# A change to a kernel

A Trainium2 kernel in raw Bass. Each change is traced through the code before it is run; then its result is given, and at the end why.

## The inputs

From the reference program:

~~~python
D_MODEL = 2048
BATCH = 1
SEQ = 512
DEPTH = 2
CHUNK = 64
Q_BLOCK = 2 * CHUNK
N_A = (DEPTH + 1) // 2
N_B = DEPTH - N_A
D_RNN = 5 * D_MODEL // 4
LRU_BLOCKS = 10
LRU_BW = D_RNN // LRU_BLOCKS
CONV_W = 4
LRU_C = 8.0
N_HEADS = 16
HEAD_DIM = 128
D_ATTN = N_HEADS * HEAD_DIM
EPS = 1e-6
kernel_name = "hawk_stickbreak_yoco_trunk"
_drawn_inputs = setup_inputs
def setup_inputs(seed: int = 0) -> dict:
    key = jax.random.key(seed)
    ks = jax.random.split(key, 20)
    def nrm(k, shape, scale):
        return jax.random.normal(k, shape, jnp.float32) * scale
    x = nrm(ks[0], (BATCH, SEQ, D_MODEL), 1.0)
    a_norm = 1.0 + nrm(ks[1], (N_A, D_MODEL), 0.01)
    a_w_in = nrm(ks[2], (N_A, D_MODEL, 2 * D_RNN), D_MODEL ** -0.5)
    a_conv_w = nrm(ks[3], (N_A, CONV_W, D_RNN), CONV_W ** -0.5)
    a_conv_b = nrm(ks[4], (N_A, D_RNN), 0.01)
    a_w_r = nrm(ks[5], (N_A, LRU_BLOCKS, LRU_BW, LRU_BW), LRU_BW ** -0.5)
    a_b_r = nrm(ks[6], (N_A, D_RNN), 0.01)
    a_w_i = nrm(ks[7], (N_A, LRU_BLOCKS, LRU_BW, LRU_BW), LRU_BW ** -0.5)
    a_b_i = nrm(ks[8], (N_A, D_RNN), 0.01)
    u = jax.random.uniform(ks[9], (N_A, D_RNN), jnp.float32, minval=0.9, maxval=0.999)
    a_root = u ** (1.0 / LRU_C)
    a_lambda = jnp.log(a_root) - jnp.log1p(-a_root)
    a_w_out = nrm(ks[10], (N_A, D_RNN, D_MODEL), D_RNN ** -0.5)
    kv_norm = 1.0 + nrm(ks[11], (D_MODEL,), 0.01)
    w_kv = nrm(ks[12], (D_MODEL, 2 * D_ATTN), D_MODEL ** -0.5)
    b_norm = 1.0 + nrm(ks[13], (N_B, D_MODEL), 0.01)
    b_w_in = nrm(ks[14], (N_B, D_MODEL, 2 * D_ATTN), D_MODEL ** -0.5)
    b_w_out = nrm(ks[15], (N_B, D_ATTN, D_MODEL), D_ATTN ** -0.5)
    final_norm = 1.0 + nrm(ks[16], (D_MODEL,), 0.01)
    return {
        "x": x, "a_norm": a_norm, "a_w_in": a_w_in, "a_conv_w": a_conv_w,
        "a_conv_b": a_conv_b, "a_w_r": a_w_r, "a_b_r": a_b_r, "a_w_i": a_w_i,
        "a_b_i": a_b_i, "a_lambda": a_lambda, "a_w_out": a_w_out,
        "kv_norm": kv_norm, "w_kv": w_kv, "b_norm": b_norm, "b_w_in": b_w_in,
        "b_w_out": b_w_out, "final_norm": final_norm,
    }
def setup_inputs(seed=0):
    import zlib
    import numpy as np
    out = dict(_drawn_inputs(seed))
    spreads = {}
    factors = {'a_norm': 8.0,
     'a_b_r': 8.0,
     'a_b_i': 8.0,
     'kv_norm': 8.0,
     'b_norm': 8.0,
     'final_norm': 5.808}
    for name, (base, spread) in spreads.items():
        noise = np.random.default_rng([zlib.crc32(name.encode()), seed]).standard_normal(out[name].shape)
        drawn = base * np.exp(spread * noise) if base else spread * noise
        out[name] = __import__('jax').numpy.asarray(drawn.astype(out[name].dtype))
    for name, factor in factors.items():
        out[name] = (out[name] * factor).astype(out[name].dtype)
    return out
~~~

## The kernel

This version passes the check below. Parts that the changes do not touch are left out, as marked.

~~~python
from contextlib import ExitStack
import concourse.bass as bass
from concourse import mybir
F32 = mybir.dt.float32
F32R = mybir.dt.float32r
ACT = mybir.ActivationFunctionType
ALU = mybir.AluOpType
AX = mybir.AxisListType
P = 128
S = 512
D = 2048
R = 2560
KD = D // P
KR = R // P
TT = S // P
HEADS = 16
PAIRS = HEADS // 2
BLOCKS = 10
TAPS = 4
EPS = 1e-6
LRU_C = 8.0
SCALE = float(P) ** -0.5
MASKED = -1e30
RING = 4
AHEAD = 12
LOOK = AHEAD - RING
TURN = 10
N1, N2, N3, N4 = 36, 20, 32, 64
B1, B2, B3 = BLOCKS // 2, KD // 4, PAIRS
U1 = 0
U2 = U1 + N1 * B1
U3 = U2 + N2 * B2
U4 = U3 + N3 * B3
UEND = U4 + N4
C_CONV, C_CB, C_BR, C_BI, C_LAM, C_GA, C_GKV, C_GB = 0, 80, 100, 120, 140, 160, 176, 192
NC = 208
NORM_ROWS, A_ROWS, B_ROWS = (C_GA, 48), (0, 120), (C_BI, 40)
X_CHUNKS = (0, 2, 4, 8, 12, 16)
FULL_GROUPS, U_HALF, U_LAST = 3, 48, 56
Z_AT = {3: (4, 0), 2: (5, 0), 0: (5, 384), 1: (6, 0)}
WT_AT = {0: (4, 0), 1: (5, 0), 3: (5, 384), 2: (6, 0)}
W_OFF = {0: 0, 1: 128, 2: 384, 3: 768}
K_OFF = {0: 0, 1: 129, 2: 386, 3: 771}
WT_OFF = {0: 0, 1: 512, 3: 896, 2: 1024}
BANK_COLS = ((4, 0, 512), (5, 512, 512), (6, 1024, 256))
I_ORDER = (3, 2, 0, 1)
LOG1P_TERMS = (1 / 17, 1 / 15, 1 / 13, 1 / 11, 1 / 9, 1 / 7, 1 / 5, 1 / 3)
def build(nc, x, a_norm, a_w_in, a_conv_w, a_conv_b, a_w_r, a_b_r, a_w_i, a_b_i, a_lambda, a_w_out,
          kv_norm, w_kv, b_norm, b_w_in, b_w_out, final_norm, out):
    with ExitStack() as ctx:
        def sb(name, shape, dt=F32, scope=ctx):
            return scope.enter_context(nc.sbuf_tensor(name, shape, dt))
        def sem(name):
            return ctx.enter_context(nc.semaphore(name))
        stage = sb("stage", [P, RING, 512])
# ... lines 56 to 60 left out
        ident = sb("ident", [P, P])
# ... lines 62 to 66 left out
        ss = sb("ss", [P, TT])
        diag = sb("diag", [P, TT, P])
        rs_tok = sb("rs_tok", [P, TT])
        small = sb("small", [P, 3, TT])
        ss5 = sb("ss5", [P, TT, 5])
# ... lines 72 to 82 left out
                xc_hi = sb("xc_hi", [P, 2, S], F32R, mem1)
                xc_lo = sb("xc_lo", [P, 2, S], F32R, mem1)
                gate = sb("gate", [P, 2, S], F32, mem1)
                rbuf = sb("rbuf", [P, 2, S], F32, mem1)
                tbuf = sb("tbuf", [P, 2, S], F32, mem1)
                abuf = sb("abuf", [P, 2, S], F32, mem1)
            with ExitStack() as mem2:
                x1 = sb("x1", [P, 2, S], F32, mem2)
                sq = sb("sq", [P, 2, S], F32, mem2)
                acc = sb("acc", [P, S], F32, mem2)
        with ExitStack() as mem34:
            o_hi = sb("o_hi", [P, HEADS, S], F32R, mem34)
            o_lo = sb("o_lo", [P, HEADS, S], F32R, mem34)
            x1_f = sb("x1_f", [P, 4, S], F32, mem34)
            with ExitStack() as mem3:
                ident_r = sb("ident_r", [P, P], F32R, mem3)
                mask_r = sb("mask_r", [P, P], F32R, mem3)
                mask_f = sb("mask_f", [P, P], F32, mem3)
                q_hi = sb("q_hi", [P, 2, S], F32R, mem3)
                q_lo = sb("q_lo", [P, 2, S], F32R, mem3)
                k_hi = sb("k_hi", [P, 2, S], F32R, mem3)
                k_lo = sb("k_lo", [P, 2, S], F32R, mem3)
                v_hi = sb("v_hi", [P, TT, 2 * P], F32R, mem3)
                v_lo = sb("v_lo", [P, TT, 2 * P], F32R, mem3)
                sg = sb("sg", [P, 2, S], F32, mem3)
                kf = sb("kf", [P, 2, S], F32, mem3)
                keep = sb("keep", [P, 1284], F32, mem3)
                wgt = sb("wgt", [P, 1280], F32, mem3)
                wt_hi = sb("wt_hi", [P, 1280], F32R, mem3)
                wt_lo = sb("wt_lo", [P, 1280], F32R, mem3)
            with ExitStack() as mem4:
                x2 = sb("x2", [P, TT, D], F32, mem4)
# ... lines 115 to 118 left out
        ps = [ctx.enter_context(nc.psum_tensor(f"ps{b}", [P, S], F32)) for b in range(8)]
# ... lines 120 to 125 left out
        lo_ready = sem("lo_ready")
        w_used = sem("w_used")
        id_made = sem("id_made")
        mask_made = sem("mask_made")
        rows_turned = sem("rows_turned")
        table_ready = sem("table_ready")
# ... lines 132 to 188 left out
        tile_done = sem("tile_done")
        x2_taken = sem("x2_taken")
        x2_sq = sem("x2_sq")
# ... lines 192 to 195 left out
        def f(ap):
            return ap.bitcast(F32)
        def gain_column(phase, j):
            if phase == 1:
                return C_GA + 2 * (j % 18 % 8) if j % 18 < 16 else None
            if phase == 3:
                return (C_GB if j // 8 < 2 else C_GKV) + 2 * (j % 8)
            return None
        def ahead(phase, n, last, q):
            u = q + AHEAD
            if u < n or not last:
                return phase, u % n, u
            return phase + 1, u - n, u
        block = ctx.enter_context(nc.Block())
        @block.sync
        def _(sp):
            def load(src, j, first, u):
                if not first:
                    sp.wait_ge(lo_ready, u - RING + 1)
                dst = stage[:, j % RING, :]
                if src.shape[0] == 2 * P:
                    dst = dst.rearrange("p (k c) -> p k c", k=2)
                    src = src.rearrange("(k p) c -> p k c", p=P)
                sp.dma_start(dst, src).then_inc(stage_full[j % RING], 16)
            def at(col, width=256):
                return bass.ds(col if isinstance(col, int) else sp.snap(col), width)
            def src1(n, j):
                j = j % 18
                if j >= 16:
                    w = a_w_r if j == 16 else a_w_i
                    return w[0, at(n, 1), :, :].rearrange("a r c -> (a r) c")
                return a_w_in[0, 256 * (j % 8):256 * (j % 8) + 256, at(n * 256 + (j // 8) * R)]
            def src3(p, j):
                w, half = ((b_w_in[0], 1), (b_w_in[0], 0), (w_kv, 0), (w_kv, 1))[j // 8]
                w = w.rearrange("r (n c) -> n r c", c=256)
                return w[at(p + half * PAIRS, 1), 256 * (j % 8):256 * (j % 8) + 256, :].rearrange("n r c -> (n r) c")
            def rows_of(dst, first, src, signal):
                sp.dma_start(dst[first:first + src.shape[0], :], src).then_inc(signal, 16)
            def load_x(c):
                a, b = P * X_CHUNKS[c], P * X_CHUNKS[c + 1]
                sp.dma_start(xraw[:, :, a:b], x_v[:, :, a:b]).then_inc(x_in[c], 16)
            def by_tile(v):
                return v.rearrange("a (t p) -> (a t) p", p=P)
            x_v = x.rearrange("b (t p) n -> p (b t) n", p=P)
            rows_of(rows_n, 0, by_tile(a_norm), norm_rows_in)
            load_x(0)
            rows_of(rows_n, 16, kv_norm.rearrange("(t p) -> t p", p=P), norm_rows_in)
            rows_of(rows_n, 32, by_tile(b_norm), norm_rows_in)
            load(src1(0, 0), 0, True, 0)
            for c in range(1, 4):
                load_x(c)
                load(src1(0, c), c, True, c)
            load_x(4)
            for dst, first, src in ((rows_a, 0, a_conv_w.rearrange("a k (t p) -> (a k t) p", p=P)),
                                    (rows_a, 80, by_tile(a_conv_b)), (rows_a, 100, by_tile(a_b_r)),
                                    (rows_b, 0, by_tile(a_b_i)), (rows_b, 20, by_tile(a_lambda))):
                rows_of(dst, first, src, rows_in)
            for j in range(RING, N1):
                load(src1(j // 18, j), j, False, U1 + j)
            with sp.Fori(1, B1) as it:
                for j in range(N1):
                    load(src1(it * 2 + j // 18, j), j, False, it * N1 + (U1 + j))
            with sp.Fori(0, B2) as it:
                for j in range(N2):
                    rows = 256 * (j % 10)
                    load(a_w_out[0, rows:rows + 256, at(it * 512 + 256 * (j // 10))], j, False,
                         it * N2 + (U2 + j))
            with sp.Fori(0, B3) as it:
                for j in range(N3):
                    load(src3(it, j), j, False, it * N3 + (U3 + j))
            for j in range(N4):
                if j < U_HALF:
# ... lines 268 to 285 left out
        def _(pe):
            def product(dst, a_hi, a_lo, b_hi, b_lo, start, stop, check=True):
                for n, (a, b) in enumerate(((a_hi, b_hi), (a_hi, b_lo), (a_lo, b_hi))):
                    mm = pe.matmul(dst, a, b, start=start and n == 0, stop=stop and n == 2,
                                   skip_group_check=not check)
                return mm
            def unit_t(j, u, bank, m_hi, m_lo, k0, k_end):
                pe.wait_ge(lo_ready, u + 1)
                s = j % RING
                for kk in range(2):
                    for m in range(2):
                        c = 256 * kk + P * m
                        mm = product(ps[bank + m][:, :], w_hi[:, s, c:c + P], w_lo[:, s, c:c + P],
                                     m_hi[:, k0 + kk, :], m_lo[:, k0 + kk, :],
                                     k0 + kk == 0, k0 + kk == k_end - 1)
                mm.then_inc(w_used, 1)
            def turn_rows(rows, piece):
                c, n = piece
                return pe.transpose(ps[3][:, c:c + n], rows[0:n, :], ident[0:n, 0:n])
            def turn_x(k0):
                if k0 in X_CHUNKS:
                    pe.wait_ge(x_in[X_CHUNKS.index(k0)], 16)
                for k in (k0, k0 + 1):
                    if k >= 4:
                        pe.wait_ge(x_lo_ready, k - 3)
                    for t in range(TT):
                        mm = pe.transpose(ps[4 + k % 4][:, P * t:P * t + P], xraw[:, t, P * k:P * k + P],
                                          ident[:, :])
                    mm.then_inc(x_turned, 1)
            def spread(nth):
                pe.wait_ge(diag_ready, nth)
                pe.matmul(ps[4][:, :], ones[:, :], diag[:, :, :].rearrange("p t n -> p (t n)"),
                          start=True, stop=True).then_inc(rs_spread, 1)
            def unit1(it, j):
                u = it * N1 + (U1 + j)
                b, jj = j // 18, j % 18
                if jj < 16:
                    unit_t(j, u, 2 * (jj // 8), x_hi, x_lo, 2 * (jj % 8), KD)
                else:
                    if jj == 16:
                        pe.wait_ge(xc_lo_ready, it * 4 + (2 * b + 2))
                    unit_t(j, u, 4 + 2 * (jj - 16), xc_hi, xc_lo, 0, 2)
# ... lines 328 to 331 left out
            for j in range(8):
                if j < 7:
                    turn_x(2 * j + 2)
                if j == 3:
                    pe.wait_ge(table_ready, 1)
                    pe.wait_ge(rows_in, 16 * 5)
                    turn_rows(rows_a, A_ROWS)
# ... lines 339 to 355 left out
            def proj3(j, u):
                if j < 24:
                    unit_t(j, u, 2 * (j // 8 % 2), x_hi, x_lo, 2 * (j % 8), KD)
                    return
                pe.wait_ge(lo_ready, u + 1)
                s = j % RING
                for kk in range(2):
                    k = 2 * (j % 8) + kk
                    for t in range(TT):
                        mm = product(ps[2 + t // 2][:, 256 * (t % 2):256 * (t % 2) + 256],
                                     x_hi[:, k, P * t:P * t + P], x_lo[:, k, P * t:P * t + P],
                                     w_hi[:, s, 256 * kk:256 * kk + 256], w_lo[:, s, 256 * kk:256 * kk + 256],
                                     k == 0 and t % 2 == 0, k == KD - 1, check=False)
                mm.then_inc(w_used, 1)
            def scores(p, h):
                pe.wait_ge(qk_lo_ready, p * 4 + 4)
                if h == 1:
                    pe.wait_ge(wt_lo_ready, p * 6 + 3)
                for i in I_ORDER:
                    bank, c = Z_AT[i]
                    n = P * (i + 1)
                    product(ps[bank][:, c:c + n], q_hi[:, h, P * i:P * i + P], q_lo[:, h, P * i:P * i + P],
                            k_hi[:, h, 0:n], k_lo[:, h, 0:n], True, False, check=False)
                    mm = pe.matmul(ps[bank][:, c + n - P:c + n], ident_r[:, :], mask_r[:, :],
                                   start=False, stop=True, skip_group_check=True)
                    if i != 2:
                        mm.then_inc(z_ready, 1)
            def turn_weights(p, h):
                pe.wait_ge(wgt_ready, p * 8 + (4 * h + 4))
                for k in (0, 1, 3, 2):
                    bank, c = WT_AT[k]
                    for i in range(k, TT):
                        mm = pe.transpose(ps[bank][:, c + P * (i - k):c + P * (i - k) + P],
                                          wgt[:, W_OFF[i] + P * k:W_OFF[i] + P * k + P], ident[:, :])
                    if k != 1:
                        mm.then_inc(wt_turned, 1)
            def values(p, h):
                pe.wait_ge(wt_lo_ready, p * 6 + (3 * h + 3))
                pe.wait_ge(v_lo_ready, p * 4 + 4)
                if h == 1:
                    pe.wait_ge(o_f, p * 2 + 1)
                for k in range(TT):
                    a, n = WT_OFF[k], S - P * k
                    mm = product(ps[7][:, P * k:S], v_hi[:, k, P * h:P * h + P], v_lo[:, k, P * h:P * h + P],
                                 wt_hi[:, a:a + n], wt_lo[:, a:a + n], k == 0, k == TT - 1, check=False)
                mm.then_inc(pv_done, 1)
            for j in range(TURN):
                if j < 8:
                    pe.wait_ge(x1_lo_ready, 2 * j + 2)
                if j == 6:
                    pe.wait_ge(acc_step, 2 + KD)
                    for t in range(TT):
                        mm = pe.matmul(ps[5][:, t:t + 1], acc[:, P * t:P * t + P], ones[:, 0:1],
                                       start=True, stop=True)
                    mm.then_inc(stat_ready, 1)
                proj3(j, U3 + j)
            spread(2)
            pe.wait_ge(mask_made, 4)
            def pair_rest(p, next_unit):
                for j in range(TURN, N3 + TURN):
# ... lines 416 to 431 left out
            with pe.Fori(0, B3 - 1) as it:
                pair_rest(it, lambda j: proj3(j, it * N3 + (U3 + N3 + j)))
            def add_x1(bank, t, k0, n):
                for m in range(n):
                    mm = pe.matmul(bank[:, P * m:P * m + P], x1_f[:, (k0 + m) % 4, P * t:P * t + P], ident[:, :],
                                   is_transpose=True, start=m == 0, stop=False, skip_group_check=True)
                return mm
            def unit4(j):
# ... lines 440 to 445 left out
                if k == 0:
# ... lines 447 to 451 left out
                    if n == 4:
                        mm.then_inc(x1_f_used, 1)
                pe.wait_ge(lo_ready, U4 + j + 1)
                s, w = j % RING, 512 // heads
                for kk in range(heads):
                    for t in range(TT):
                        mm = product(ps[4 * (c % 2) + t][:, 0:w], o_hi[:, k + kk, P * t:P * t + P],
                                     o_lo[:, k + kk, P * t:P * t + P], w_hi[:, s, w * kk:w * kk + w],
                                     w_lo[:, s, w * kk:w * kk + w], False, k + kk == KD - 1, check=False)
                mm.then_inc(w_used, 1)
            def last_columns():
                pe.wait_ge(x1_f_ready, KD)
                for t in range(TT):
                    add_x1(ps[t], t, KD - 2, 2)
                    for j in range(8):
                        if t == 0:
                            pe.wait_ge(lo_ready, U4 + U_LAST + j + 1)
                        hi_w, lo_w = (last_hi, last_lo) if j < 4 else (w_hi, w_lo)
                        for kk in range(2):
                            k, c = 2 * j + kk, 256 * kk
                            mm = product(ps[t][:, 0:256], o_hi[:, k, P * t:P * t + P], o_lo[:, k, P * t:P * t + P],
                                         hi_w[:, j % 4, c:c + 256], lo_w[:, j % 4, c:c + 256],
                                         False, k == KD - 1, check=False)
                    mm.then_inc(tile_done, 1)
            pair_rest(B3 - 1, unit4)
            for j in range(TURN, U_LAST):
# ... lines 478 to 480 left out
        def _(act):
            def split_hi(phase, j, slot):
                col = gain_column(phase, j)
                if col is None:
                    nc.scalar.activation(w_hi[:, slot, :], stage[:, slot, :], ACT.Copy).then_inc(hi_ready, 1)
                    return
                nc.scalar.activation(w_hi[:, slot, 0:256], stage[:, slot, 0:256], ACT.Identity,
                                     scale=cT[:, col:col + 1])
                nc.scalar.activation(w_hi[:, slot, 256:512], stage[:, slot, 256:512], ACT.Identity,
                                     scale=cT[:, col + 1:col + 2]).then_inc(hi_ready, 1)
            def hi(phase, j, u):
                act.wait_ge(stage_full[u % RING], 16 * (u // RING + 1))
                if u >= RING:
                    act.wait_ge(w_used, u - RING + 1)
                split_hi(phase, j, u % RING)
            def hi_at(phase, n, base, it, last, q):
                ph, j, off = ahead(phase, n, last, q)
                slot = off % RING
                first = base + off - slot
                act.wait_ge(stage_full[slot], it * (4 * n) + (4 * first + 16))
                act.wait_ge(w_used, it * n + (base + off - RING + 1))
                split_hi(ph, j, slot)
            def x_parts(a, b):
                for k in range(a, b):
                    act.wait_ge(x_turned, k + 1)
                    nc.scalar.copy(x_hi[:, k, :], ps[4 + k % 4][:, :]).then_inc(x_hi_ready, 1)
            act.wait_ge(table_ready, 1)
            for j in range(8):
                x_parts(2 * j, 2 * j + 2)
                hi(1, j, U1 + j)
                if j == 4:
                    act.wait_ge(lam_exp, 1)
                    nc.scalar.activation(lam[:, 1, :], lam[:, 0, :], ACT.Exp, scale=-1.0).then_inc(lam_exp, 1)
                if j >= 1:
                    c = (j - 1) // 2
                    for t in (0, 1) if j % 2 else (2, 3):
                        xs = xraw[:, t, 512 * c:512 * c + 512]
                        nc.scalar.activation(xs, xs, ACT.Square, accum_out=ss5[:, t, c:c + 1]).then_inc(ss_ready, 1)
            hi(1, 8, U1 + 8)
            act.wait_ge(sqrt_in, 1)
            nc.scalar.activation(small[:, 1, :], small[:, 1, :], ACT.Sqrt).then_inc(sqrt_out, 1)
            for j in range(9, AHEAD):
                hi(1, j, U1 + j)
            def work1(it, pos):
                b = 1 if pos >= 26 else 0
                rel = pos - 18 * b
                if rel == 11:
                    for m in range(2):
                        act.wait_ge(conv_step, it * 16 + (8 * b + 7 + m))
                        nc.scalar.copy(xc_hi[:, m, :], xc[:, m, :]).then_inc(xc_hi_ready, 1)
                if rel == 16:
                    for m in range(2):
                        act.wait_ge(gate_taken, it * 4 + (2 * b + m + 1))
                        nc.scalar.activation(rbuf[:, m, :], gate[:, m, :], ACT.Sigmoid).then_inc(gate_sig, 1)
                if pos in range(18, 26) or pos in range(36, 44):
# ... lines 536 to 538 left out
                    if rel == 0:
                        act.wait_ge(w_used, it * N1 + (U1 + 18 * b + 18))
                        for m in range(2):
                            act.wait_ge(gate_ready, it * 4 + (2 * b + m + 1))
# ... lines 543 to 547 left out
                    if rel == 1:
# ... lines 549 to 555 left out
                        for m in range(2):
                            act.wait_ge(a_ready, it * 4 + (2 * b + m + 1))
                            nc.scalar.activation(rbuf[:, m, :], abuf[:, m, :], ACT.Square).then_inc(a2_ready, 1)
                    if rel == 3:
                        for m in range(2):
# ... lines 561 to 567 left out
            def body1(it, last):
                for q in range(N1):
                    hi_at(1, N1, U1, it, last, q)
                    work1(it, q + LOOK)
# ... lines 572 to 574 left out
            def work2(it, pos):
                for b in range(2):
                    if pos == 10 * b + 11:
                        for m in range(2):
                            act.wait_ge(res_step, it * 8 + (4 * b + m + 3))
                            act.wait_ge(acc_step, it * 4 + (2 * b + m + 1))
                            nc.scalar.activation(sq[:, m, :], x1[:, m, :], ACT.Square).then_inc(sq_ready, 1)
                            nc.scalar.copy(x_hi[:, bass.ds(it * 4 + (2 * b + m), 1), :],
                                           x1[:, m:m + 1, :]).then_inc(x1_hi_ready, 1)
            def body2(it, last):
                for q in range(N2):
                    hi_at(2, N2, U2, it, last, q)
                    work2(it, q + LOOK)
                    if last and q + LOOK == 26:
                        act.wait_ge(sqrt_in, 2)
                        nc.scalar.activation(small[:, 1, :], small[:, 1, :], ACT.Sqrt).then_inc(sqrt_out, 1)
            with act.Fori(0, B2 - 1) as it:
                body2(it, False)
            body2(B2 - 1, True)
            def sticks(p, h, tiles):
                for i in tiles:
                    bank, c = Z_AT[i]
                    n = P * (i + 1)
                    act.wait_ge(z_ready, p * 6 + (3 * h + bank - 3))
                    nc.scalar.activation(keep[:, K_OFF[i]:K_OFF[i] + n], ps[bank][:, c:c + n], ACT.Sigmoid,
                                         scale=-SCALE).then_inc(sig_ready, 1)
                    nc.scalar.activation(wgt[:, W_OFF[i]:W_OFF[i] + n], ps[bank][:, c:c + n], ACT.Sigmoid,
                                         scale=SCALE).then_inc(sig_ready, 1)
            def turned_hi(p, h):
                for n, (bank, a, w) in enumerate(BANK_COLS):
                    act.wait_ge(wt_turned, p * 6 + (3 * h + n + 1))
                    nc.scalar.copy(wt_hi[:, a:a + w], ps[bank][:, 0:w]).then_inc(wt_hi_ready, 1)
            def out_hi(p, h):
                act.wait_ge(o_f, p * 2 + (h + 1))
                nc.scalar.copy(o_hi[:, bass.ds(p * 2 + h, 1), :], kf[:, h:h + 1, :]).then_inc(o_hi_ready, 1)
            def work3(p, pos):
# ... lines 611 to 615 left out
                for at, (dst, c) in ((15, (q_hi, 0)), (23, (k_hi, 2))):
                    if pos == at:
                        for m in range(2):
                            act.wait_ge(qk_f, p * 4 + (c + m + 1))
                            nc.scalar.copy(dst[:, m, :], kf[:, m, :]).then_inc(qk_hi_ready, 1)
                if pos == 31:
                    act.wait_ge(w_used, p * N3 + (U3 + N3))
                    for t in range(TT):
                        nc.scalar.activation(v_hi[:, t, :], ps[2 + t // 2][:, 256 * (t % 2):256 * (t % 2) + 256],
                                             ACT.Identity, scale=rs_tok[:, t:t + 1]).then_inc(v_hi_ready, 1)
                if pos in (25, 31):
                    sticks(p, pos // 31, (3, 2))
# ... lines 628 to 633 left out
            def body3(p, last):
                for q in range(N3):
                    if q + LOOK == 23:
                        work3(p, q + LOOK)
                    hi_at(3, N3, U3, p, last, q)
                    if q + LOOK != 23:
                        work3(p, q + LOOK)
            with act.Fori(0, B3 - 1) as it:
                body3(it, False)
            body3(B3 - 1, True)
            def square(bank, w, t, c, nth):
                act.wait_ge(x2_taken, nth)
                nc.scalar.activation(bank[:, 0:w], bank[:, 0:w], ACT.Square,
                                     accum_out=ss5[:, t, c:c + 1]).then_inc(x2_sq, 1)
            def squares(c):
                for t in range(TT):
                    square(ps[4 * (c % 2) + t], 512 if c < FULL_GROUPS else 256, t, c, TT * c + t + 1)
            for u in range(AHEAD, N4):
                act.wait_ge(stage_full[u % RING], 16 * ((U4 + u) // RING + 1))
                if u < U_LAST:
                    act.wait_ge(w_used, U4 + u - RING + 1)
                    split_hi(4, u, u % RING)
                elif u < U_LAST + 4:
                    nc.scalar.activation(last_hi[:, u % RING, :], stage[:, u % RING, :], ACT.Copy).then_inc(hi_ready, 1)
                else:
                    act.wait_ge(w_used, U4 + u - 8 + 1)
                    split_hi(4, u, u % RING)
                if u in (20, 36, 52):
                    squares((u - 20) // 16)
            squares(FULL_GROUPS)
            for t in range(TT):
                square(ps[t], 256, t, 4, 4 * TT + t + 1)
                act.wait_ge(sqrt_in, 3 + t)
                nc.scalar.activation(small[:, 1, t:t + 1], small[:, 1, t:t + 1], ACT.Sqrt).then_inc(sqrt_out, 1)
                act.wait_ge(rs_ready, 3 + t)
                nc.scalar.activation(x2[:, t, 0:D // 2], x2[:, t, 0:D // 2], ACT.Identity,
                                     scale=rs_tok[:, t:t + 1]).then_inc(scaled_a, 1)
        @block.vector
        def _(dve):
            own = [0]
            def link(ins):
                own[0] += 1
                ins.then_inc(dve_small, 1)
                dve.wait_ge(dve_small, own[0])
            def lo(phase, j, slot, u):
                dve.wait_ge(hi_ready, u + 1)
                col = gain_column(phase, j)
                if col is None:
                    nc.vector.tensor_tensor(w_lo[:, slot, :], stage[:, slot, :], f(w_hi[:, slot, :]),
                                            ALU.subtract).then_inc(lo_ready, 1)
                    return
                nc.vector.scalar_tensor_tensor(w_lo[:, slot, 0:256], stage[:, slot, 0:256], cT[:, col:col + 1],
                                               f(w_hi[:, slot, 0:256]), ALU.mult, ALU.subtract)
                nc.vector.scalar_tensor_tensor(w_lo[:, slot, 256:512], stage[:, slot, 256:512],
                                               cT[:, col + 1:col + 2], f(w_hi[:, slot, 256:512]),
                                               ALU.mult, ALU.subtract).then_inc(lo_ready, 1)
            def lo_at(phase, n, base, it, last, q):
                ph, j, off = ahead(phase, n, last, q)
                lo(ph, j, off % RING, it * n + (base + off))
            def rsqrt(total, mean, root, tmp, dst, nth):
                link(nc.vector.tensor_scalar(mean, total, 1.0 / D, EPS, ALU.mult, ALU.add))
                nc.vector.reciprocal(root, mean).then_inc(sqrt_in, 1)
                dve.wait_ge(sqrt_out, nth)
                link(nc.vector.tensor_tensor(tmp, root, root, ALU.mult))
                link(nc.vector.tensor_tensor(tmp, tmp, mean, ALU.mult))
                link(nc.vector.tensor_scalar(tmp, tmp, -0.5, 1.5, ALU.mult, ALU.add))
                nc.vector.tensor_tensor(dst, root, tmp, ALU.mult).then_inc(rs_ready, 1)
                dve.wait_ge(rs_ready, nth)
            def diagonals():
                for t in range(TT):
                    ins = nc.vector.tensor_scalar(diag[:, t, :], ident[:, :], rs_tok[:, t:t + 1], None, ALU.mult)
                ins.then_inc(diag_ready, 1)
            def take_rb(nth):
                dve.wait_ge(rs_spread, nth)
                nc.vector.tensor_copy(rb[:, :], ps[4][:, :]).then_inc(rb_ready, 1)
                dve.wait_ge(rb_ready, nth)
            def x_parts(a, b):
                for k in range(a, b):
                    dve.wait_ge(x_hi_ready, k + 1)
                    nc.vector.tensor_tensor(x_lo[:, k, :], ps[4 + k % 4][:, :], f(x_hi[:, k, :]),
                                            ALU.subtract).then_inc(x_lo_ready, 1)
            def table(piece, nth):
                c, n = piece
                dve.wait_ge(rows_turned, nth)
                return nc.vector.tensor_copy(cT[:, c:c + n], ps[3][:, c:c + n])
            table(NORM_ROWS, 1).then_inc(table_ready, 1)
            absl, e, s, s2, po, mx = (lam[:, n, :] for n in range(6))
            for j in range(8):
                x_parts(2 * j, 2 * j + 2)
                if j == 0:
                    dve.wait_ge(table_ready, 1)
                lo(1, j, j % RING, U1 + j)
                if j == 3:
                    table((0, C_GA), 2).then_inc(table_ready, 1)
                    dve.wait_ge(table_ready, 2)
                    lm = cT[:, C_LAM:C_LAM + KR]
                    link(nc.vector.tensor_scalar(mx, lm, -1.0, 0.0, ALU.mult, ALU.max))
                    nc.vector.scalar_tensor_tensor(absl, mx, 2.0, lm, ALU.mult, ALU.add).then_inc(lam_exp, 1)
            lo(1, 8, 8 % RING, U1 + 8)
            dve.wait_ge(x_turned, KD)
            for t in (2, 3):
                xs = xraw[:, t, D - 512:D]
                link(nc.vector.tensor_tensor_reduce(xs, xs, xs, 1.0, 0.0, ALU.mult, ALU.add, ss5[:, t, 3:4]))
            dve.wait_ge(ss_ready, 14)
            link(nc.vector.tensor_reduce(ss[:, :], ss5[:, :, 0:4], AX.X, ALU.add))
            rsqrt(ss[:, :], small[:, 0, :], small[:, 1, :], small[:, 2, :], rs_tok[:, :], 1)
            diagonals()
            for j in range(9, AHEAD):
                lo(1, j, j % RING, U1 + j)
            dve.wait_ge(lam_exp, 2)
            link(nc.vector.tensor_scalar(s, e, 2.0, None, ALU.add))
            link(nc.vector.reciprocal(s, s))
            link(nc.vector.tensor_tensor(s, s, e, ALU.mult))
# ... lines 747 to 754 left out
            def work1(it, pos):
                for b in range(2):
                    rel = pos - 18 * b
                    t0 = it * 4 + 2 * b
                    if rel == 8:
                        dve.wait_ge(w_used, it * N1 + (U1 + 18 * b + 8))
                        for m in range(2):
                            nc.vector.tensor_tensor(ib[:, m, :], ps[m][:, :], rb[:, :],
# ... lines 763 to 812 left out
            def body1(it, last):
                for q in range(N1):
                    lo_at(1, N1, U1, it, last, q)
                    work1(it, q + LOOK)
# ... lines 817 to 843 left out
            def body2(it, last):
                for q in range(N2):
                    lo_at(2, N2, U2, it, last, q)
                    work2(it, q + LOOK)
                    if last and q + LOOK == 26:
                        dve.wait_ge(stat_ready, 1)
                        rsqrt(ps[5][:, 0:TT], small[:, 0, :], small[:, 1, :], small[:, 2, :], rs_tok[:, :], 2)
                        diagonals()
# ... lines 852 to 868 left out
            def turned_lo(p, h):
                for n, (bank, a, w) in enumerate(BANK_COLS):
                    dve.wait_ge(wt_hi_ready, p * 6 + (3 * h + n + 1))
                    nc.vector.tensor_tensor(wt_lo[:, a:a + w], ps[bank][:, 0:w], f(wt_hi[:, a:a + w]),
                                            ALU.subtract).then_inc(wt_lo_ready, 1)
            def out_f(p, h):
                dve.wait_ge(pv_done, p * 2 + (h + 1))
                dve.wait_ge(qk_lo_ready, p * 4 + 4)
                nc.vector.tensor_tensor(kf[:, h, :], ps[7][:, :], sg[:, h, :], ALU.mult).then_inc(o_f, 1)
# ... lines 878 to 911 left out
            def body3(p, last):
                for q in range(N3):
                    if q + LOOK == 23:
                        work3(p, q + LOOK)
                    lo_at(3, N3, U3, p, last, q)
                    if q + LOOK != 23:
                        work3(p, q + LOOK)
            with dve.Fori(0, B3 - 1) as it:
                body3(it, False)
            body3(B3 - 1, True)
            def take(bank, t, c, w):
                nc.vector.tensor_tensor(x2[:, t, c:c + w], bank[:, 0:w], g_fin[:, c:c + w],
                                        ALU.mult).then_inc(x2_taken, 1)
            for u in range(AHEAD, N4):
                if U_LAST <= u < U_LAST + 4:
                    dve.wait_ge(hi_ready, U4 + u + 1)
                    nc.vector.tensor_tensor(last_lo[:, u % RING, :], stage[:, u % RING, :],
                                            f(last_hi[:, u % RING, :]), ALU.subtract).then_inc(lo_ready, 1)
                else:
                    lo(4, u, u % RING, U4 + u)
                if u in (20, 36, 52):
                    c = (u - 20) // 16
                    if c == 0:
                        dve.wait_ge(g_fin_in, 16)
                    dve.wait_ge(w_used, U4 + KD * (c + 1))
                    for t in range(TT):
                        take(ps[4 * (c % 2) + t], t, 512 * c, 512)
            dve.wait_ge(w_used, U4 + U_LAST)
            for t in range(TT):
                take(ps[4 * (FULL_GROUPS % 2) + t], t, 512 * FULL_GROUPS, 256)
            for t in range(TT):
                dve.wait_ge(tile_done, t + 1)
                take(ps[t], t, D - 256, 256)
                dve.wait_ge(x2_sq, 4 * TT + t + 1)
                one = slice(t, t + 1)
                link(nc.vector.tensor_reduce(ss[:, one], ss5[:, t, :], AX.X, ALU.add))
                rsqrt(ss[:, one], small[:, 0, one], small[:, 1, one], small[:, 2, one], rs_tok[:, one], 3 + t)
                nc.vector.tensor_scalar(x2[:, t, D // 2:D], x2[:, t, D // 2:D], rs_tok[:, one], None,
                                        ALU.mult).then_inc(scaled_b, 1)
        @block.gpsimd
        def _(pool):
            nc.gpsimd.memset(ident[:, :], 0.0).then_inc(id_made, 1)
            nc.gpsimd.memset(ones[:, :], 1.0).then_inc(id_made, 1)
            pool.wait_ge(id_made, 2)
            nc.gpsimd.affine_select(out=ident[:, :], in_=ident[:, :], compare_op=ALU.not_equal, fill=1.0, base=0,
                                    pattern=[[-1, P]], channel_multiplier=1).then_inc(id_made, 1)
            pool.wait_ge(diag_ready, 1)
            nc.gpsimd.memset(xbp[:, :, 0:3], 0.0).then_inc(y_lo_ready, 1)
            with pool.Fori(0, BLOCKS) as n:
                for m in range(2):
                    pool.wait_ge(xc_hi_ready, n * 2 + (m + 1))
                    nc.gpsimd.tensor_tensor(xc_lo[:, m, :], xc[:, m, :], f(xc_hi[:, m, :]),
                                            ALU.subtract).then_inc(xc_lo_ready, 1)
                for m in range(2):
                    pool.wait_ge(ri_ready, n * 4 + (m + 3))
                    nc.gpsimd.tensor_tensor(ib[:, m, :], ib[:, m, :], xc[:, m, :], ALU.mult).then_inc(ix_ready, 1)
                for m in range(2):
                    pool.wait_ge(y_hi_ready, n * 2 + (m + 1))
# ... lines 970 to 972 left out
            for half in range(2):
                nc.gpsimd.memset(acc[:, 256 * half:256 * half + 256], 0.0).then_inc(acc_step, 1)
            with pool.Fori(0, KD // 2) as n:
                for m in range(2):
                    pool.wait_ge(sq_ready, n * 2 + (m + 1))
                    pool.wait_ge(acc_step, n * 2 + (m + 2))
                    nc.gpsimd.tensor_tensor(acc[:, :], acc[:, :], sq[:, m, :], ALU.add).then_inc(acc_step, 1)
            def x1_parts(c):
                if c:
                    pool.wait_ge(x1_f_used, c)
                for n in range(4):
                    nc.gpsimd.tensor_tensor(x1_f[:, n, :], f(x_hi[:, 4 * c + n, :]), f(x_lo[:, 4 * c + n, :]),
                                            ALU.add).then_inc(x1_f_ready, 1)
            pool.wait_ge(diag_ready, 2)
            nc.gpsimd.memset(keep[:, :], 1.0).then_inc(o_lo_ready, 1)
            nc.gpsimd.memset(mask_f[:, :], 0.0).then_inc(mask_made, 1)
            pool.wait_ge(mask_made, 1)
            nc.gpsimd.affine_select(out=mask_f[:, :], in_=mask_f[:, :], compare_op=ALU.is_gt, fill=MASKED,
                                    base=0, pattern=[[-1, P]], channel_multiplier=1).then_inc(mask_made, 1)
            pool.wait_ge(mask_made, 2)
            nc.gpsimd.tensor_copy(ident_r[:, :], ident[:, :]).then_inc(mask_made, 1)
            nc.gpsimd.tensor_copy(mask_r[:, :], mask_f[:, :]).then_inc(mask_made, 1)
            x1_parts(0)
            with pool.Fori(0, PAIRS) as p:
                for dst, src, c in ((q_lo, q_hi, 0), (k_lo, k_hi, 2)):
                    for m in range(2):
                        pool.wait_ge(qk_hi_ready, p * 4 + (c + m + 1))
                        nc.gpsimd.tensor_tensor(dst[:, m, :], kf[:, m, :], f(src[:, m, :]),
                                                ALU.subtract).then_inc(qk_lo_ready, 1)
                for h in range(2):
                    pool.wait_ge(o_hi_ready, p * 2 + (h + 1))
                    nc.gpsimd.tensor_tensor(o_lo[:, bass.ds(p * 2 + h, 1), :], kf[:, h:h + 1, :],
                                            f(o_hi[:, bass.ds(p * 2 + h, 1), :]),
                                            ALU.subtract).then_inc(o_lo_ready, 1)
            for c in range(1, 4):
                x1_parts(c)
_INS = ["x", "a_norm", "a_w_in", "a_conv_w", "a_conv_b", "a_w_r", "a_b_r", "a_w_i", "a_b_i", "a_lambda",
        "a_w_out", "kv_norm", "w_kv", "b_norm", "b_w_in", "b_w_out", "final_norm"]
def kernel(**inputs):
    import numpy as _np
    import concourse.bacc as _bacc
    from concourse import mybir as _mybir
    from concourse.bass_utils import run_bass_kernel_spmd as _run
    nc = _bacc.Bacc("TRN2", target_bir_lowering=False, num_devices=1, dynamic_dma_scratch_size=1024)
    f32 = _mybir.dt.float32
    arrays, args = {}, []
    for name in _INS:
        a = _np.ascontiguousarray(inputs[name])
        arrays[f"in_{name}"] = a
        args.append(nc.dram_tensor(f"in_{name}", a.shape, _mybir.dt.from_np(a.dtype), kind="ExternalInput").ap())
    args.append(nc.dram_tensor("out_0", (1, S, D), f32, kind="ExternalOutput").ap())
# ... lines 1024 to 1027 left out
~~~

## The check

Each version is built for the chip and then run in the instruction-level simulator with its race detector on. The run must end, and the outputs must be finite and agree with the reference within bounds. A version can fail by a data race, a semaphore race, a deadlock, NaN or inf, wrong values, a read of memory that it has not written, or a refusal by the build. The simulator fills memory that was never written with NaN and refuses most reads of bytes that still belong to an earlier tile. The race detector takes semaphore waits and drains, with what follows from them, as order. Queue order serves between TensorE's matmuls and transposes, except in the row-tile case below; on another engine it does not order a compute instruction's write after an earlier compute instruction's read, whatever the distance. It also counts as data races, when nothing orders them, two engines on one PSUM bank and 32-partition quadrant, reads included; two matmuls from different row tiles of one tiling mode into one bank and quadrant; and two Pool instructions in which different Q7 cores both read or both write the same 16 partitions, the cores being counted from each operand's start partition. A wait on an engine's compute instruction covers its earlier compute instructions. Most reads of SBUF or PSUM bytes last written under another tensor's name are refused, padding included.

## Change 1, to the kernel above

~~~diff
--- before.py
+++ after.py
@@ -3,6 +3,7 @@
 from concourse import mybir
 F32 = mybir.dt.float32
 F32R = mybir.dt.float32r
+BF16 = mybir.dt.bfloat16
 ACT = mybir.ActivationFunctionType
 ALU = mybir.AluOpType
 AX = mybir.AxisListType
@@ -20,7 +21,7 @@
 EPS = 1e-6
 LRU_C = 8.0
 SCALE = float(P) ** -0.5
-MASKED = -1e30
+MASKED = -2.0 ** 100
 RING = 4
 AHEAD = 12
 LOOK = AHEAD - RING
@@ -95,8 +96,8 @@
             o_lo = sb("o_lo", [P, HEADS, S], F32R, mem34)
             x1_f = sb("x1_f", [P, 4, S], F32, mem34)
             with ExitStack() as mem3:
-                ident_r = sb("ident_r", [P, P], F32R, mem3)
-                mask_r = sb("mask_r", [P, P], F32R, mem3)
+                ident_b = sb("ident_b", [P, P], BF16, mem3)
+                mask_b = sb("mask_b", [P, P], BF16, mem3)
                 mask_f = sb("mask_f", [P, P], F32, mem3)
                 q_hi = sb("q_hi", [P, 2, S], F32R, mem3)
                 q_lo = sb("q_lo", [P, 2, S], F32R, mem3)
@@ -238,10 +239,10 @@
                 return v.rearrange("a (t p) -> (a t) p", p=P)
             x_v = x.rearrange("b (t p) n -> p (b t) n", p=P)
             rows_of(rows_n, 0, by_tile(a_norm), norm_rows_in)
+            load(src1(0, 0), 0, True, 0)
             load_x(0)
             rows_of(rows_n, 16, kv_norm.rearrange("(t p) -> t p", p=P), norm_rows_in)
             rows_of(rows_n, 32, by_tile(b_norm), norm_rows_in)
-            load(src1(0, 0), 0, True, 0)
             for c in range(1, 4):
                 load_x(c)
                 load(src1(0, c), c, True, c)
@@ -376,7 +377,7 @@
                     n = P * (i + 1)
                     product(ps[bank][:, c:c + n], q_hi[:, h, P * i:P * i + P], q_lo[:, h, P * i:P * i + P],
                             k_hi[:, h, 0:n], k_lo[:, h, 0:n], True, False, check=False)
-                    mm = pe.matmul(ps[bank][:, c + n - P:c + n], ident_r[:, :], mask_r[:, :],
+                    mm = pe.matmul(ps[bank][:, c + n - P:c + n], ident_b[:, :], mask_b[:, :],
                                    start=False, stop=True, skip_group_check=True)
                     if i != 2:
                         mm.then_inc(z_ready, 1)
@@ -505,9 +506,13 @@
                     act.wait_ge(x_turned, k + 1)
                     nc.scalar.copy(x_hi[:, k, :], ps[4 + k % 4][:, :]).then_inc(x_hi_ready, 1)
             act.wait_ge(table_ready, 1)
+            hi(1, 0, U1)
             for j in range(8):
                 x_parts(2 * j, 2 * j + 2)
-                hi(1, j, U1 + j)
+                if j:
+                    hi(1, j, U1 + j)
+                if j == 7:
+                    hi(1, 8, U1 + 8)
                 if j == 4:
                     act.wait_ge(lam_exp, 1)
                     nc.scalar.activation(lam[:, 1, :], lam[:, 0, :], ACT.Exp, scale=-1.0).then_inc(lam_exp, 1)
@@ -516,7 +521,6 @@
                     for t in (0, 1) if j % 2 else (2, 3):
                         xs = xraw[:, t, 512 * c:512 * c + 512]
                         nc.scalar.activation(xs, xs, ACT.Square, accum_out=ss5[:, t, c:c + 1]).then_inc(ss_ready, 1)
-            hi(1, 8, U1 + 8)
             act.wait_ge(sqrt_in, 1)
             nc.scalar.activation(small[:, 1, :], small[:, 1, :], ACT.Sqrt).then_inc(sqrt_out, 1)
             for j in range(9, AHEAD):
@@ -661,8 +665,11 @@
                 if u in (20, 36, 52):
                     squares((u - 20) // 16)
             squares(FULL_GROUPS)
+            act.wait_ge(lo_ready, UEND)
             for t in range(TT):
-                square(ps[t], 256, t, 4, 4 * TT + t + 1)
+                act.wait_ge(tile_done, t + 1)
+                nc.scalar.activation(stage[:, 0, 0:256], ps[t][:, 0:256], ACT.Square,
+                                     accum_out=ss5[:, t, 4:5]).then_inc(x2_sq, 1)
                 act.wait_ge(sqrt_in, 3 + t)
                 nc.scalar.activation(small[:, 1, t:t + 1], small[:, 1, t:t + 1], ACT.Sqrt).then_inc(sqrt_out, 1)
                 act.wait_ge(rs_ready, 3 + t)
@@ -718,11 +725,12 @@
                 return nc.vector.tensor_copy(cT[:, c:c + n], ps[3][:, c:c + n])
             table(NORM_ROWS, 1).then_inc(table_ready, 1)
             absl, e, s, s2, po, mx = (lam[:, n, :] for n in range(6))
+            dve.wait_ge(table_ready, 1)
+            lo(1, 0, 0, U1)
             for j in range(8):
                 x_parts(2 * j, 2 * j + 2)
-                if j == 0:
-                    dve.wait_ge(table_ready, 1)
-                lo(1, j, j % RING, U1 + j)
+                if j:
+                    lo(1, j, j % RING, U1 + j)
                 if j == 3:
                     table((0, C_GA), 2).then_inc(table_ready, 1)
                     dve.wait_ge(table_ready, 2)
@@ -990,8 +998,8 @@
             nc.gpsimd.affine_select(out=mask_f[:, :], in_=mask_f[:, :], compare_op=ALU.is_gt, fill=MASKED,
                                     base=0, pattern=[[-1, P]], channel_multiplier=1).then_inc(mask_made, 1)
             pool.wait_ge(mask_made, 2)
-            nc.gpsimd.tensor_copy(ident_r[:, :], ident[:, :]).then_inc(mask_made, 1)
-            nc.gpsimd.tensor_copy(mask_r[:, :], mask_f[:, :]).then_inc(mask_made, 1)
+            nc.gpsimd.tensor_copy(ident_b[:, :], ident[:, :]).then_inc(mask_made, 1)
+            nc.gpsimd.tensor_copy(mask_b[:, :], mask_f[:, :]).then_inc(mask_made, 1)
             x1_parts(0)
             with pool.Fori(0, PAIRS) as p:
                 for dst, src, c in ((q_lo, q_hi, 0), (k_lo, k_hi, 2)):
~~~

### Trace

1. The hunks in order.
- `BF16` is defined.
- `MASKED` goes from -1e30 to -2**100.
- `ident_r`, `mask_r` (F32R) become `ident_b`, `mask_b` (BF16), [128,128], in `mem3`.
- SP: `load(src1(0, 0), 0, True, 0)` moves ahead of `load_x(0)`; `stage` slot 0, `stage_full[0]`.
- PE `scores`: the mask matmul into `ps[4..6]` takes the bf16 operands.
- ACT start: `hi(1, 0, U1)` moves before `x_parts(0, 2)`; `hi(1, 8, ...)` moves into trip j=7, ahead of its squares; `hi_ready`, `w_used`, `ss_ready`.
- The old `hi(1, 8, ...)` after the loop goes.
- ACT tail: new `wait_ge(lo_ready, UEND)`; `square(ps[t], 256, t, 4, ...)` is replaced by a wait on `tile_done` and a Square from `ps[t][:, 0:256]` into `stage[:, 0, 0:256]`; `ss5[:, t, 4:5]`, `x2_sq`.
- DVE start: the `table_ready` wait and `lo(1, 0, 0, U1)` move before `x_parts(0, 2)`.
- Pool: the copies write `ident_b`, `mask_b`; `mask_made`.

2. Mask operands. Are they written under their names before PE reads them? Pool's two `tensor_copy` lines raise `mask_made` to 3 and 4, and PE has `pe.wait_ge(mask_made, 4)` before `pair_rest`. The values 0, 1 and -2**100 are exact in bf16, whose exponent range is that of fp32. Both operands are bf16 in SBUF and the output is fp32 in PSUM. Identity times mask adds -2**100 or 0, which is finite; the sigmoids with scale ±`SCALE` give 1 for `keep` and 0 for `wgt` on masked entries. Each tensor shrinks from 512 to 256 bytes per partition, so the later `mem3` tensors sit 512 bytes lower; the first Pool writes into `mem3` still follow `pool.wait_ge(diag_ready, 2)`. Nothing is open in the printed lines.

3. SP order. The load has `first` true, so it holds no wait. It still adds 16 to `stage_full[0]`, and the next load into slot 0 (j=4) waits `lo_ready >= 1`. `norm_rows_in` still receives three increments. Only issue order moves.

4. Can the new start order deadlock? ACT `hi(1, 0, 0)` needs `table_ready >= 1` and `stage_full[0] >= 16`, with no `w_used` wait as u=0 < `RING`. DVE's `table(NORM_ROWS, 1)` gives `table_ready` 1; DVE waits on it, then `lo` waits `hi_ready >= 1`, which ACT gives without needing anything further from DVE. `lo(1, 0, 0, 0)` reads `cT[:, 160:162]`, inside `NORM_ROWS` = (160, 48), after that wait. Then j=0 runs `x_parts(0, 2)` on both engines. `hi_ready` and `lo_ready` still count units 0, 1, 2, ... in order. The PE lines 328 to 331 and 339 to 355 are left out. ACT and DVE now give unit 0 earlier and demand nothing new of PE for it, which closes the cycle question.

5. `hi(1, 8, 8)` inside j=7. It waits `stage_full[0] >= 48` and `w_used >= 5`. Before the change only the two j=7 squares (c=3, t=0 and 1, `ss_ready` 13 and 14) stood ahead of it. The consumer `dve.wait_ge(ss_ready, 14)` comes after DVE's `lo(1, 8, ...)`, so unit 8's split never depended on those squares. Do the in-place squares of `xraw[:, t, 1536:2048]` still follow PE's transposes of k=12 to 15? ACT's `x_parts(14, 16)` waits `x_turned >= 16` at the top of the trip. The count is 7 trips × 2 = 14, matching the wait.

6. The new write to `stage[:, 0, 0:256]`. U2 = 180, U3 = 180 + 80 = 260, U4 = 260 + 256 = 516, UEND = 580. The last unit in slot 0 is u=60 of phase 4 (absolute 576). DVE's read of it is covered by `lo_ready >= 580`, the final count, so the wait can be met. ACT's own `split_hi` read of that slot raised `hi_ready` to 577, which DVE waited for before raising `lo_ready`, so that read is ordered too. The write at trip t+1 follows the one at trip t through `x2_sq`, DVE's `rsqrt`, and ACT's wait on `sqrt_in >= 3 + t`. SP lines 268 to 285 are left out; whether anything there uses `stage` later is not visible.

7. Which wait leaves with the removed call? `square` begins with `act.wait_ge(x2_taken, nth)`, here nth = 17 + t. `x2_taken` counts 12 from the three full groups, 4 from the half group, then 17 to 20 from `take(ps[t], t, D - 256, 256)`. That wait put ACT's access to `ps[t]` after DVE's read. The new lines wait on `lo_ready >= 580` and `tile_done >= t + 1` only.

8. Trip t=0 by hand. PE ends tile 0 in `last_columns` with `mm.then_inc(tile_done, 1)`. DVE: `dve.wait_ge(tile_done, 1)`, then `tensor_tensor(x2[:, 0, 1792:2048], ps[0][:, 0:256], g_fin[...])`. ACT: `act.wait_ge(tile_done, 1)`, then Square reading `ps[0][:, 0:256]`. Does an earlier wait order them? ACT's last wait on `x2_taken` is in `squares(FULL_GROUPS)`, value 16, the take of `ps[7]`; `lo_ready` 580 is raised by DVE before those takes. Both precede the take of `ps[0]`. In the other direction DVE waits `x2_sq >= 17` only after its take. So two engines read bank 0 on all 128 partitions, released by the same increment, with no order between them.

9. Do two reads count? The check lists two engines on one PSUM bank and quadrant as a data race, reads included. The Trainium skill, "PSUM — Partial Sum Buffer", states that a ScalarE read paired with a VectorE read on one bank and quadrant raises the collision error and mostly returns wrong data. Moving the Square's output to SBUF removes the write, not the collision.

10. Trips t=1 and t=3. ACT's Square of `ps[1]` follows `rs_ready >= 3`, which DVE raises in trip 0, before its take of `ps[1]`; DVE's take follows `sqrt_out >= 3`, raised before ACT's Square of `ps[1]`. The pair is unordered again. At t=3 the values are `tile_done` 4, `rs_ready` 5, `sqrt_out` 5, with the same gap on `ps[3]`.

11. Remaining counts. `x2_sq` still runs 16 then 17 to 20, so `ss5[:, t, 4:5]` is written before DVE's reduce. PE's writes to `ps[t]` are covered for ACT by `tile_done`. No wait in the tail becomes unreachable.

12. Weighing. Steps 2 to 6 close on printed waits, the bf16 mask matmul being a new operand form the build must accept. The fault in steps 7 to 10 lies in printed lines and holds on every schedule, since no semaphore chain links the two reads. The run should reach the tail and be stopped there by a data race between ACT's Square and DVE's `take` on `ps[0]`.

Verdict before the run: it fails with a data race (chance of passing: 4 in 100).

### Result

The version failed with a data race.

~~~text
PsumBankConflict: PSUM bank conflict (core 0): Activation READ(ps0) and the earlier DVE READ(ps0) both use PSUM bank 0, partitions 0-31, and nothing orders them: the earlier instruction is DVE instruction #1653 and engine Activation is only synchronized with DVE instructions through #1652.
Prior Instruction I-8111 : DVE TensorTensor wait:S[tile_done]>=1 out=[dt.float32@x2_set+1792:[[8192, 128], [1, 256]]] in=[dt.float32@ps0_set:[[512, 128], [1, 256]], dt.float32@g_fin_set+1792:[[2048, 128], [1, 256]]] op=AluOpType.mult  update:S[x2_taken]++1
Current Instruction I-6480 : ACT Activation wait:S[tile_done]>=1 out=[dt.float32@stage_set:[[2048, 128], [1, 256]], dt.float32@ss5_set+4:[[20, 128], [1, 1]]] in=[dt.float32@ps0_set:[[512, 128], [1, 256]], 0, 1, 0] func=ActivationFunctionType.Square  update:S[x2_sq]++1
~~~

## Trying a fix

Steps 7 and 8 found this fault: ACT's Square and DVE's `take` both read `ps0` behind `tile_done` >= 1. ACT is synchronized through DVE #1652, while the take is #1653. The repair can restore `x2_taken` >= 17 + t before the Square; its output can stay in `stage`.

~~~diff
--- before.py
+++ after.py
@@ -668,5 +668,5 @@
             act.wait_ge(lo_ready, UEND)
             for t in range(TT):
-                act.wait_ge(tile_done, t + 1)
+                act.wait_ge(x2_taken, 4 * TT + t + 1)
                 nc.scalar.activation(stage[:, 0, 0:256], ps[t][:, 0:256], ACT.Square,
                                      accum_out=ss5[:, t, 4:5]).then_inc(x2_sq, 1)
~~~

The four full and half groups give `x2_taken` 16, so 17 to 20 are the takes of `ps[0]` to `ps[3]`, each behind its `tile_done`; PE's writes are therefore covered too. DVE waits on `x2_sq` only after the take, so no cycle forms. The Square's write to `stage` is ordered by `lo_ready` 580 and the `sqrt_in` chain. What remains is a hidden use of `stage` in left-out SP lines or a value error, both unlikely. Chance of passing: 93 in 100.

The patched version passed the check.

The run confirms that waiting on `x2_taken` at 17 + t orders ACT's Square after the `take` in all four trips, since one patched line serves them all; the patched version was not run on a chip. This cures the fault. It gives up the start of the Square at `tile_done`, so the Square again follows the `take`, while its output stays in `stage`. The pass does not prove the other hunks one by one.

## Why change 1 failed

The deciding rule is that two engines may not use one PSUM bank and quadrant unordered, reads included. The check lists it, and the Trainium skill, "PSUM — Partial Sum Buffer", agrees. Before the change, `act.wait_ge(x2_taken, nth)` inside `square` protected these lines.

By that page, overlapping reads on a chip raise `PSUM_COLLISION` and mostly return wrong data (not run).

The trace in hindsight. Steps 7 and 8 decided it, and they hold. Step 6 left one doubt on left-out lines, SP's later use of `stage`, which step 12's "close on printed waits" passes over; step 4 names left-out PE lines but closes its question by argument. The patched version keeps the new start order, the `stage[:, 0, 0:256]` write and step 2's bf16 mask matmul, and its pass settles these for the build and simulator only. Step 10's pairs on `ps[1]` and `ps[3]` are the same fault, not reported by the failing run; the patched version's `x2_taken` wait orders them too.

To carry over. When a helper call that reads or writes PSUM is replaced by inline code, list the waits the helper held, and check that each other engine's access to that bank and quadrant is still ordered before or after it. Waiting on the same producer semaphore does not by itself order two readers, and moving an output to SBUF does not remove the bank conflict while the input is still read from PSUM.
